# A change to a kernel

A Trainium2 kernel in raw Bass. Each change is traced through the code before it is run; then its result is given, and at the end why.

## The inputs

From the reference program:

~~~python
D_MODEL = 1024
BATCH = 1
SEQ = 512
DEPTH = 1
N_MIXERS = 2
N_META = 16
FOX_HEADS = 16
FOX_HEAD_DIM = D_MODEL // FOX_HEADS
FOX_Q_BLOCK = 128
HGRN_EXPAND = 128
HGRN_HEADS = D_MODEL // HGRN_EXPAND
HGRN_DK = HGRN_EXPAND
HGRN_DV = D_MODEL // HGRN_HEADS
HGRN_CHUNK = 64
FFN_HIDDEN = -(-8 * D_MODEL // (3 * 256)) * 256
N_FOX = (DEPTH + N_MIXERS - 1) // N_MIXERS
N_HGRN = DEPTH // N_MIXERS
EPS = 1e-6
GLA_HEADS = 4
GLA_DK = D_MODEL // 2 // GLA_HEADS
GLA_DV = D_MODEL // GLA_HEADS
GLA_GATE_RANK = 16
GLA_GATE_TAU = 16.0
GLA_CHUNK = 64
GLA_IN = 2 * GLA_HEADS * GLA_DK + GLA_HEADS * GLA_DV + GLA_GATE_RANK + GLA_HEADS * GLA_DV
MLA_HEADS = 8
MLA_NOPE = 128
MLA_ROPE = 64
MLA_V = D_MODEL // MLA_HEADS
MLA_Q_LORA = D_MODEL // 4
MLA_KV_LORA = D_MODEL // 8
MLA_IN = MLA_Q_LORA + MLA_KV_LORA + MLA_ROPE
MLA_SCALE = (MLA_NOPE + MLA_ROPE) ** -0.5
ROPE_THETA = 10000.0
Q_BLOCK = 128
MOE_GROUPS = 8
MOE_PER_GROUP = 8
MOE_EXPERTS = MOE_GROUPS * MOE_PER_GROUP
def setup_inputs(seed=0):
    out = dict(first_inputs(seed))
    for name, value in second_inputs(seed + 1).items():
        if name != "x":
            out[name + "_2"] = value
    return out
def setup_inputs(seed=0):
    import zlib
    import numpy as np
    out = dict(_drawn_inputs(seed))
    spreads = {}
    factors = {'attn_norm': 3.454, 'fox_q_norm': 5.936, 'fox_k_norm': 4.235, 'ffn_norm': 4.125}
    for name, (base, spread) in spreads.items():
        noise = np.random.default_rng([zlib.crc32(name.encode()), seed]).standard_normal(out[name].shape)
        drawn = base * np.exp(spread * noise) if base else spread * noise
        out[name] = __import__('jax').numpy.asarray(drawn.astype(out[name].dtype))
    for name, factor in factors.items():
        out[name] = (out[name] * factor).astype(out[name].dtype)
    return out
~~~

## The kernel

This version passes the check below. Parts that the changes do not touch are left out, as marked.

~~~python
from contextlib import ExitStack
import concourse.bass as bass
from concourse import mybir
F32 = mybir.dt.float32
F32R = mybir.dt.float32r
I32 = mybir.dt.int32
U32 = mybir.dt.uint32
ALU = mybir.AluOpType
ACT = mybir.ActivationFunctionType
AX = mybir.AxisListType.X
P = 128
EPS = 1e-6
NEG = -1e30
W_SLOTS = 2
CK_SLOTS = 4
# ... lines 16 to 21 left out
        self.eng, self.sem, self.n = eng, sem, 0
# ... lines 23 to 27 left out
    def link(self, ins):
        self.inc(ins)
        self.wait()
# ... lines 31 to 33 left out
def program(nc, x, meta_tokens, attn_norm, ffn_norm, final_norm, fox_w_in, fox_b_f, fox_q_norm, fox_k_norm,
            fox_w_out, ffn_w_in, ffn_w_out, attn_norm_2, ffn_norm_2, final_norm_2, gla_w_in, gla_w_gate,
            gla_b_gate, gla_out_norm, gla_w_o, moe_w_group, moe_w_expert, moe_w1, moe_w3, moe_w2, out):
    _, SEQ, D = x.shape
    META = meta_tokens.shape[0]
    T = SEQ // P
    KD = D // P
    HEADS = fox_b_f.shape[1]
    HD = D // HEADS
    HA = HD + 2
    FH = ffn_w_out.shape[1]
    FT = FH // P
    GH = 4
    GK = gla_w_gate.shape[2] // GH
    GV = gla_out_norm.shape[1]
    RANK = gla_w_gate.shape[1]
    QK = GH * GK
    CH = 64
# ... lines 52 to 65 left out
    with ExitStack() as ctx:
        def sb(name, cols, dt=F32):
            return ctx.enter_context(nc.sbuf_tensor(name, [P, cols], dt))
        def sem(name):
            return ctx.enter_context(nc.semaphore(name))
        ps = ctx.enter_context(nc.psum_tensor("ps", [P, 8 * 512], F32))
        def bank(b, n=1):
            return ps[:, b * 512:(b + n) * 512]
        def with_halves(name, cols, at, n):
            plain = sb(name, cols)
            return plain, nc.alloc_sbuf_tensor_at(name + "_halves", [P, n], F32R, offset=nc.sbuf_base - 4 * (cols - at))
        wring, wsplit = with_halves("wring", W_SLOTS * 4096 + CK_SLOTS * 1024, W_SLOTS * 4096, CK_SLOTS * 1024)
        big, bigr = with_halves("big", 16384, 0, 16384)
        xres_t = sb("xres", T * D)
        hT_t, hTr = with_halves("hT", KD * SEQ, 0, KD * SEQ)
        xn_t = sb("xn", T * D)
# ... lines 82 to 93 stand in the diff
        strict = sb("strict", P)
        ones = sb("ones", P)
        amask = sb("amask", P)
        gmask = sb("gmask", P)
        ss = sb("ss", 8)
        rstd = sb("rstd", 8)
        ssq = sb("ssq", 9 * HEADS)
        rsq = sb("rsq", 9 * HEADS)
        zf = sb("zf", 5 * HEADS)
# ... lines 103 to 107 left out
        rinv = sb("rinv", 64)
        decay = sb("decay", GH * NCH)
        ssg = sb("ssg", 3 * GH * T)
        half = sb("half", 2 * GH)
        alrT = xn_t[:, 0:SEQ]
        reset = xn_t[:, SEQ:2 * SEQ]
        xres = xres_t[:, :].rearrange("p (t d) -> p t d", t=T)
# ... lines 115 to 121 stand in the diff
        metan = big[0:META, D:2 * D]
        at = [0]
        def part(n):
            at[0] += n
            return arena[:, at[0] - n:at[0]]
        qa = [part(T * HA).rearrange("p (t d) -> p t d", t=T) for _ in range(2)]
        ka = [part(T * HA).rearrange("p (t d) -> p t d", t=T) for _ in range(2)]
        kam = [part(HA) for _ in range(2)]
        QT = [part(SEQ) for _ in range(2)]
        KT = [part(META + SEQ) for _ in range(2)]
        Pb = [part(META + SEQ) for _ in range(3)]
# ... lines 133 to 138 stand in the diff
        act_h = [bigr[:, f * SEQ:(f + 1) * SEQ] for f in range(FA)]
        act_l = [bigr[:, (FA + f) * SEQ:(FA + f + 1) * SEQ] for f in range(FA)]
        hTl_first = [bigr[:, (k // 2) * 4 * D + 3 * D + (k % 2) * SEQ:(k // 2) * 4 * D + 3 * D + (k % 2 + 1) * SEQ] for k in range(KD)]
        hTl_later = [bigr[:, 12288 + k * SEQ:12288 + (k + 1) * SEQ] for k in range(KD)]
        qT = big[:, 0:2048].rearrange("p (h s) -> p h s", h=GH)
        kT = big[:, 2048:4096].rearrange("p (h s) -> p h s", h=GH)
        gz = big[:, 4096:6144].rearrange("p (h s) -> p h s", h=GH)
# ... lines 146 to 155 left out
        s_w = [sem(f"weights_in_{i}") for i in range(W_SLOTS)]
        s_hi = sem("chunk_high_half")
        s_lo = sem("chunk_low_half")
        s_ck = sem("chunk_used")
        s_hf = sem("halves_summed")
        s_act = sem("hidden_split")
# ... lines 162 to 168 stand in the diff
        s_pool = sem("pool_self")
        s_ms = sem("mean_square_ready")
        s_pw = sem("root_taken")
        s_dve = sem("dve_self")
        s_act = sem("act_self")
        s_ss = sem("squares_summed")
        s_xn = sem("normed")
        s_tp = sem("transposed")
        s_tpA = sem("transposed_out_act")
        s_tpD = sem("transposed_out_dve")
        s_mB = sem("proj_done")
        s_eA = sem("proj_out_act")
        s_eD = sem("proj_out_dve")
        s_mg = sem("gate_proj_done")
# ... lines 183 to 186 left out
        s_rs = sem("head_rstd")
        s_hr = sem("head_roots")
# ... lines 189 to 257 left out
        W0 = fox_w_in[0].rearrange("(k p) n -> p k n", p=P)
        WO = fox_w_out[0].rearrange("(k p) n -> p k n", p=P)
        WI = ffn_w_in[0].rearrange("(k p) n -> p k n", p=P)
        W2 = ffn_w_out[0].rearrange("(k p) n -> p k n", p=P)
        WG = gla_w_in[0].rearrange("(k p) n -> p k n", p=P)
        WGO = gla_w_o[0].rearrange("(k p) n -> p k n", p=P)
        tiles, tile_at, tile_ready, tile_release = [], {}, {}, {}
        slot_count = [0] * W_SLOTS
# ... lines 266 to 272 stand in the diff
            view = wring[:, slot * 4096:slot * 4096 + k * cols].rearrange("p (k n) -> p k n", k=k)
            slot_count[slot] += 16 * len(parts)
            if release is None:
                chunk_at[name] = len(chunks)
                for c in range(k if cols == 512 else 1):
                    chunks.append((name, c) if cols == 512 else (name, None))
                    if ends is None or c < k - 1 and cols == 512:
                        n_ck[0] += 1
# ... lines 281 to 306 stand in the diff
        wo_end = len(chunks)
        n_ck[0] -= CK_SLOTS - 1
        n_out = 8
        halves = [(0, FA), (FA, FT)]
        out_tiles = {}
        for f0, f1 in halves:
# ... lines 313 to 315 left out
            for j in range(2):
                n_out += 4
                out_tiles[f0, j] = []
                for a in range(f0, f1, 8):
                    n = min(8, f1 - a)
                    add_tile(f"out{j}_{a}", 512, [(0, n, 0, W2[:, a:a + n, j * 512:(j + 1) * 512])],
                             ends=(s_mO, n_out) if a + n == f1 else None)
# ... lines 323 to 326 left out
        for name, c0, n in (("a", 2 * QK + D, 1), ("q", 0, 1), ("k", QK, 1), ("v", 2 * QK, 2), ("r", 2 * QK + D + RANK, 2)):
            for j in range(n):
# ... lines 329 to 333 left out
                cols = RANK if name == "a" else 512
                parts = [(0, KD, 0, WG[:, :, c0 + j * 512:c0 + j * 512 + cols])]
# ... lines 336 to 342 left out
        for j in range(2):
            add_tile(f"gwo{j}", 512, [(0, KD, 0, WGO[:, :, j * 512:(j + 1) * 512])],
                     ends=(s_mO, n_out + 4 * (j + 1)))
# ... lines 346 to 352 left out
        def chunk_views(c):
            name, k = chunks[c]
            src = tile_at[name] if k is None else tile_at[name][:, k, :]
            o = (c % CK_SLOTS) * 1024
            if k is None:
                n = src.shape[1] * src.shape[2]
                return (src,) + tuple(wsplit[:, o + i * 512:o + i * 512 + n].rearrange("p (k n) -> p k n", k=src.shape[1]) for i in range(2))
            return src, wsplit[:, o:o + 512], wsplit[:, o + 512:o + 1024]
        for end in (wo_end, ffn_end, len(chunks)):
            last_together(end)
# ... lines 363 to 369 stand in the diff
            if c == attn_end:
                act.wait_ge(s_mg, 2 * T)
            if c == gla_end:
                act.wait_ge(s_mr, 2 * T)
            act.copy(hi, src).then_inc(s_hi, 1)
        def low_half(pool, c):
            src, hi, lo = chunk_views(c)
            pool.wait_ge(s_hi, c + 1)
            pool.tensor_tensor(lo, src, hi, ALU.subtract).then_inc(s_lo, 1)
        F_ACT = [2 * KD - 1, 2 * KD + 5, 3 * KD + 1, 3 * KD + 5]
        F_POOL = [2 * KD + 4, 3 * KD, 3 * KD + 4]
# ... lines 381 to 385 left out
        def evacs(units, u):
            return sum(v[3] == units[u][3] for v in units[:u + 1])
# ... lines 388 to 446 left out
        sidx = sb("sidx", E_SLOTS, I32)
        @block.sync
        def _(sp):
            for t in range(T):
                sp.dma_start(xres[:, t, :], x[0, t * P:(t + 1) * P, :]).then_inc(s_x[t], 16)
            for w, (slot, dmas, release) in enumerate(tiles):
# ... lines 453 to 459 stand in the diff
                    sp.wait_ge(s_gu, last)
                for g, src in enumerate((W1, W3)):
                    sp.dma_start(w13[:, g, :, :].rearrange("p k n -> p (k n)"), src[e]).then_inc(s_e13[j], 16)
            def down_in(e, j, last=None):
                _, w2 = eslot(j)
                if last is not None:
                    sp.wait_ge(s_my, last)
                sp.dma_start(w2.rearrange("p k n -> p (k n)"), WW2[e]).then_inc(s_e2[j], 16)
# ... lines 468 to 470 left out
            sp.wait_ge(s_go, GH * T)
            sp.dma_start(rtw[:, :, 0:GROUPS], moe_w_group[0].rearrange("(k p) n -> p k n", p=P)).then_inc(s_rtw, 16)
            sp.dma_start(rtw[:, :, GROUPS:NR], moe_w_expert[0].rearrange("(k p) n -> p k n", p=P)).then_inc(s_rtw, 16)
# ... lines 474 to 476 left out
            sp.wait_ge(*tile_release["gwo0"])
            gate_up_in(2, 2)
            sp.wait_ge(*tile_release["gwo1"])
            gate_up_in(3, 3)
            sp.wait_ge(s_mO, out_done)
            gate_up_in(4, 4)
            gate_up_in(5, 5)
            sp.wait_ge(s_rt, 1)
            for e in range(2, 5):
                down_in(e, e)
            sp.wait_ge(s_hnd, 16 * T)
            sp.wait_ge(s_tab, 1)
# ... lines 489 to 494 left out
            sp.wait_ge(s_tabs, 2)
            n_over = sp.value_load(ovf_i[0:1, SPILL:SPILL + 1], min_val=0, max_val=SPILL)
            with sp.If(n_over > 0):
                with sp.Fori(0, n_over) as i:
                    sp.wait_ge(s_my, i + EXPERTS)
# ... lines 500 to 502 left out
            sp.wait_ge(s_fin, 1)
            for t in range(T):
                sp.wait_ge(s_fin, t + 1)
                sp.dma_start(out[0, t * P:(t + 1) * P, :], xres[:, t, :]).then_inc(s_out, 16)
            sp.wait_ge(s_out, 16 * T)
# ... lines 508 to 529 stand in the diff
                squared[0] += 1
                wait(act, s_ss, n - 1)
# ... lines 532 to 553 stand in the diff
                act.activation(scr[n % 2][0:rows, :], src, ACT.Square).then_inc(s_sqh, 1)
            def proj_out(tile):
                for u, (name, j, t, eng) in enumerate(unitsB):
                    if eng == "A" and (name, j) == tile:
# ... lines 558 to 590 stand in the diff
                act.wait_ge(s_qkt, 3 * h + i + 1)
                if h >= 2 and i == 0:
                    act.wait_ge(s_S, T * (h - 1))
                dst, gain, n = ((QT[h % 2][0:HA, :], qgain, SEQ), (KT[h % 2][0:HA, META:META + SEQ], kgain, SEQ),
                                (KT[h % 2][0:HA, 0:META], kgain, META))[i]
                act.activation(dst, bank(QB)[0:HA, 0:n], ACT.Copy, scale=gain[0:HA, :]).then_inc(s_qkA, 1)
# ... lines 597 to 604 left out
            def pt_out(s):
# ... lines 606 to 610 left out
                act.copy(PT[s % 2][:, P:P * (i + 2)], ps[:, PTB + P:PTB + P * (i + 2)]).then_inc(s_ptA, 1)
            act.wait_ge(s_rs, 9)
# ... lines 613 to 622 left out
            for t in range(T):
                act.wait_ge(s_eg, T + t + 1)
                act.activation(qkvg[:, t, 3 * D:], qkvg[:, t, 3 * D:], ACT.Sigmoid).then_inc(s_sig, 1)
# ... lines 626 to 652 left out
            def gla_proj_out(kind):
                for u, (name, j, t, eng) in enumerate(unitsG):
                    if name == kind:
                        act.wait_ge(s_mG, u + 1)
                        if name == "q":
                            act.activation(qT[:, t, :], bank(u % 8), ACT.Copy, scale=float(GK) ** -0.5).then_inc(s_gA, 1)
                        else:
                            act.activation(gz[:, t, :], bank(u % 8), ACT.Identity, bias=bgate[:, t:t + 1]).then_inc(s_gA, 1)
            def factors(h):
                act.wait_ge(s_gdv, 3 * h + 1)
                act.activation(tmp1, tmp1, ACT.Exp).then_inc(s_gac, 1)
                act.wait_ge(s_gac, 7 * h + 1)
                act.activation(tmp1, tmp1, ACT.Ln, bias=1.0).then_inc(s_gac, 1)
# ... lines 666 to 668 left out
                act.activation(Ex[0], D1, ACT.Exp, scale=1 / TAU).then_inc(s_gac, 1)
                act.activation(Ex[1], D1, ACT.Exp, scale=-1 / TAU).then_inc(s_gac, 1)
                act.activation(Ex[2], gg[:, h, :], ACT.Exp, scale=1 / TAU).then_inc(s_gac, 1)
                act.activation(Ex[3], D2, ACT.Exp, scale=1 / TAU).then_inc(s_gac, 1)
                act.activation(decay[:, h * NCH:(h + 1) * NCH].rearrange("p (c a) -> p c a", a=1),
                               gg[:, h, :].rearrange("p (c s) -> p c s", c=NCH)[:, :, CH - 1:CH],
                               ACT.Exp, scale=1 / TAU).then_inc(s_gac, 1)
# ... lines 676 to 683 left out
            for h in range(GH):
                act.wait_ge(s_gU, 2 * h + 1)
                act.copy(kst[:, h, :, :], bank(h).rearrange("p (t d) -> p t d", t=T)).then_inc(s_kst, 1)
# ... lines 687 to 707 left out
            act.activation(xw[:, T:2 * T], xw[:, T:2 * T], ACT.Exp).then_inc(s_rte, 1)
            def xT_out(b, j):
                act.wait_ge(s_mx1, b + 1)
                wait(act, s_gu, b - 1)
                act.copy(xeT[j % 2].rearrange("p k c -> p (k c)"), bank(j % 2)[:, 0:KD * C]).then_inc(s_mxA, 1)
# ... lines 713 to 717 left out
            def y_out(b, j):
# ... lines 719 to 721 left out
                act.copy(ye[j % 2][:, 0:512], bank(6 + j % 2)[0:C, :]).then_inc(s_myA, 1)
# ... lines 723 to 739 left out
            with act.If(n_over > 0):
                with act.Fori(0, n_over) as i:
                    act.wait_ge(s_mx1, i + (EXPERTS + 1))
                    act.copy(xeT[0].rearrange("p k c -> p (k c)"), bank(0)[:, 0:KD * C]).then_inc(s_mxA, 1)
# ... lines 744 to 748 left out
                    act.copy(ye[0][:, 0:512], bank(6)[0:C, :]).then_inc(s_myA, 1)
# ... lines 750 to 753 left out
        def _(pe):
            def transposes(n, ready, added=0):
                if added:
                    pe.wait_ge(s_res, added)
                for t in range(T):
                    pe.wait_ge(*ready(t))
                    for k in range(KD):
                        last = pe.transpose(bank(k)[:, t * P:(t + 1) * P], xn[:, t, k * P:(k + 1) * P], ident[:, :])
# ... lines 762 to 768 stand in the diff
                return pe.matmul(out, lhs[0], rhs[0], start=False, stop=stop)
            def chunk(name, k):
                c = chunk_at[name] + (k or 0)
                pe.wait_ge(s_lo, c + 1)
                return chunk_views(c)[1:]
# ... lines 774 to 813 stand in the diff
                for t in range(T):
                    o = b[:, t * H:(t + 1) * H]
                    pe.matmul(o, ones[0:META, :], zf[0:META, T * H:(T + 1) * H], start=True, stop=False)
                    for j in range(t):
                        pe.matmul(o, ones[:, :], zf[:, j * H:(j + 1) * H], start=False, stop=False)
# ... lines 819 to 840 stand in the diff
            banks_free(unitsB, s_eA, s_eD)
            NS = HEADS * T
            def qk(h, i):
                if i == 0:
                    pe.wait_ge(s_stage, h + 1)
# ... lines 846 to 883 left out
            def gate_step(s):
# ... lines 885 to 894 left out
                if k == KD - 1:
                    last.then_inc(s_mg, 1)
# ... lines 897 to 932 left out
            def out_projection(n, name):
                for j in range(2):
                    output_sums(j, [(f"{name}{j}", k, (hTh[k], hTl_later[k]), (lambda k=k: halves_ready(n, k)) if j == 0 else lambda: None)
                                    for k in range(KD)],
                                lambda: pe.wait_ge(s_tpD, KD * (n + 1) + 1) if j else None, together=j == 1)
# ... lines 938 to 995 left out
            for c in range(NCH):
                t, r = divmod(c, 2)
                rows = slice(r * CH, (r + 1) * CH)
                for h in range(GH):
# ... lines 1000 to 1005 left out
                    if r == 0:
                        if t >= 2:
                            pe.wait_ge(s_go, (t - 2) * GH + (h | 1) + 1)
                        last = pe.matmul(o, atm[:, h, t, :], gv[:, t, h * GV:(h + 1) * GV], start=(h % 2 == 0), stop=False,
                                         skip_group_check=True)
# ... lines 1011 to 1062 left out
            def A(b, j, n):
# ... lines 1064 to 1139 left out
        def _(dve):
# ... lines 1141 to 1145 left out
            def tp_out(n, gain):
                for k in range(KD):
                    dve.wait_ge(s_tpA, KD * n + k + 1)
                    lo = (hTl_later if n else hTl_first)[k]
                    if gain is not None:
                        dve.scalar_tensor_tensor(out=lo, in0=bank(k), scalar=gain[:, k:k + 1], in1=hTh[k], op0=ALU.mult,
                                                 op1=ALU.subtract).then_inc(s_tpD, 1)
                    else:
                        dve.tensor_tensor(lo, bank(k), hTh[k], ALU.subtract).then_inc(s_tpD, 1)
            def whole_hT(lows, which=range(KD)):
                for k in which:
                    dve.tensor_tensor(hT[:, k, :], hTh[k], lows[k], ALU.add).then_inc(s_hf, 1)
            def normed_tile(t, n_ss):
# ... lines 1159 to 1189 stand in the diff
                    dve.wait_ge(s_eD, evacs(unitsB, u))
                    dve.scalar_tensor_tensor(out=zt[:, :], in0=zf[:, :], scalar=-1.0, in1=zf[:, :], op0=ALU.mult, op1=ALU.min).then_inc(s_lf, 1)
                    dve.wait_ge(s_lf, 3)
                    dve.scalar_tensor_tensor(out=zf[:, :], in0=zf[:, :], scalar=0.0, in1=zt[:, :], op0=ALU.min, op1=ALU.subtract).then_inc(s_lf, 1)
                elif name == "c":
                    n = T * H
                    me.link(dve.memset(cc[:, :], 0.0))
                    dve.tensor_copy(cc[:, 0:n], b[:, 0:n])
# ... lines 1198 to 1203 stand in the diff
                        dve.tensor_reduce(ssq[0:rows, n * H:(n + 1) * H], scr[n % 2][0:rows, :].rearrange("p (h d) -> p h d", h=H),
                                          AX, ALU.add).then_inc(s_rs, 1)
                    dve.wait_ge(s_rs, 9)
                    dve.tensor_scalar(ssq[:, :], ssq[:, :], 1.0 / HD, EPS, ALU.mult, ALU.add).then_inc(s_rs, 1)
                    dve.wait_ge(s_hr, 2)
                    me.link(dve.tensor_tensor(newton, rsq[:, :], rsq[:, :], ALU.mult))
# ... lines 1210 to 1221 stand in the diff
                i = s % T
                n = META + P * (i + 1)
                dve.wait_ge(s_S, s + 1)
                me.link(dve.tensor_tensor(sbank(s, n - P, n), sbank(s, n - P, n), amask[:, :], ALU.add))
                me.link(dve.tensor_reduce(mxn[:, s:s + 1], sbank(s, 0, n), AX, ALU.max))
                dve.tensor_scalar(mxn[:, 64 + s:65 + s], mxn[:, s:s + 1], -1.0, None, ALU.mult).then_inc(s_mx, 1)
            def attn_out(s):
# ... lines 1229 to 1231 left out
                dve.tensor_scalar(xn[:, i, h * HD:(h + 1) * HD], bank(OB)[:, 0:HD], rinv[:, s:s + 1], None, ALU.mult).then_inc(s_o, 1)
            def gate_out(g):
                j, t = divmod(g, T)
                dve.wait_ge(s_mg, g + 1)
                dve.tensor_copy(qkvg[:, t, 3 * D + j * 512:3 * D + (j + 1) * 512], bank(GB)).then_inc(s_eg, 1)
# ... lines 1237 to 1250 left out
            for t in range(T):
                dve.wait_ge(s_sig, t + 1)
                dve.tensor_tensor(xn[:, t, :], xn[:, t, :], qkvg[:, t, 3 * D:], ALU.mult).then_inc(s_og, 1)
# ... lines 1254 to 1264 left out
            def norm_tile(n_ss, n_res):
                def norm(t):
                    dve.wait_ge(s_res, n_res + T + t + 1)
                    dve.wait_ge(s_ss, n_ss + t + 1)
                    rms_scale(rstd[:, t:t + 1], ss[:, t:t + 1], D)
                    dve.tensor_scalar(xn[:, t, :], xres[:, t, :], rstd[:, t:t + 1], None, ALU.mult).then_inc(s_xn, 1)
# ... lines 1271 to 1273 left out
            def hidden_values(f0, f1):
                for f in range(f0, f1):
# ... lines 1276 to 1280 left out
                    dve.tensor_tensor(act_l[f - f0], prod[f % 2], act_h[f - f0], ALU.subtract).then_inc(s_act, 1)
            def second_input(t):
                dve.wait_ge(s_row, 16)
                dve.wait_ge(s_res, 16 + T + t + 1)
                dve.wait_ge(s_ss, 10 + NORMS.index((0, t)))
# ... lines 1286 to 1296 left out
            def gla_proj_out(kind, jj):
                for u, (name, j, t, eng) in enumerate(unitsG):
# ... lines 1299 to 1302 left out
                    if name == "a":
                        dve.tensor_copy(alrT[0:RANK, :], b[0:RANK, :]).then_inc(s_gD, 1)
# ... lines 1305 to 1521 left out
            def mean_square(t):
                dve.wait_ge(s_ss, 21 + t + 1)
# ... lines 1524 to 1537 left out
        def _(pool):
# ... lines 1539 to 1561 left out
            pool.memset(ss[:, 7:8], 0.0).then_inc(s_cst, 1)
            rooted = Count(pool, s_pw)
            def root(v):
                pool.wait_ge(s_ms, rooted.n + 1)
                rooted.inc(pool.tensor_tensor(v, v, half[0:v.shape[0], 0:v.shape[1]], ALU.pow))
# ... lines 1567 to 1574 stand in the diff
            low_halves(0, attn_end)
            H = HEADS
            pool.wait_ge(s_rs, 9)
            for b in range(2):
                me.inc(pool.memset(qa[b][:, :, HD:HD + 1], 1.0))
                me.inc(pool.memset(ka[b][:, :, HD + 1:HA], 1.0))
                me.inc(pool.memset(kam[b][0:META, HD + 1:HA], 1.0))
            me.wait()
            pool.wait_ge(s_hr, 3)
# ... lines 1584 to 1588 left out
            for h in range(H):
# ... lines 1590 to 1600 left out
                pool.tensor_copy(kam[b][0:META, HD:HD + 1], ncc[0:META, T * H + h:T * H + h + 1]).then_inc(s_stage, 1)
# ... lines 1602 to 1608 left out
            pool.dma_start(gainrow[:, :], ffn_norm_2.to_broadcast([P, D])).then_inc(s_row2, 16)
            pool.wait_ge(s_tp, KD * 4 + 1)
# ... lines 1611 to 1613 left out
            ends = [ffn_end + c for c in F_POOL] + [gla_end]
            for h in range(GH):
                low_halves(ends[h - 1] if h else ffn_end + CK_SLOTS, ends[h])
                if h == 0:
                    pool.wait_ge(s_gD, evacs(unitsG, kl))
# ... lines 1619 to 1623 left out
            for t in range(T):
                pool.wait_ge(s_er, 2 * t + 2)
                v = gr[:, t, :].rearrange("p (h n) -> p h n", h=GH)
                pool.tensor_tensor(v, v, outn[:, :].unsqueeze(1).to_broadcast([P, GH, GV]), ALU.mult).then_inc(s_gr, 1)
# ... lines 1628 to 1633 left out
            pool.dma_start(gainrow[:, :], final_norm_2.rearrange("(a n) -> a n", a=1).to_broadcast([P, D])).then_inc(s_row2, 16)
            pool.wait_ge(s_tp, KD * 5 + 1)
            small = dict(base=0, allow_small_or_imprecise_dtypes=True)
# ... lines 1637 to 1726 left out
def kernel(**inputs):
# ... lines 1728 to 1733 left out
    for name in _INS:
        a = _np.ascontiguousarray(inputs[name])
        arrays[f"in_{name}_dram"] = a
        args.append(nc.dram_tensor(f"in_{name}_dram", a.shape, _mybir.dt.from_np(a.dtype), kind="ExternalInput").ap())
    args.append(nc.dram_tensor("out_0_dram", inputs["x"].shape, _mybir.dt.float32, kind="ExternalOutput").ap())
# ... lines 1739 to 1741 left out
~~~

## The check

Each version is built for the chip and then run in the instruction-level simulator with its race detector on. The run must end, and the outputs must be finite and agree with the reference within bounds. A version can fail by a data race, a semaphore race, a deadlock, NaN or inf, wrong values, a read of memory that it has not written, or a refusal by the build. The simulator fills memory that was never written with NaN and refuses most reads of bytes that still belong to an earlier tile. The race detector takes semaphore waits and drains, with what follows from them, as order. Queue order serves between TensorE's matmuls and transposes, except in the row-tile case below; on another engine it does not order a compute instruction's write after an earlier compute instruction's read, whatever the distance. It also counts as data races, when nothing orders them, two engines on one PSUM bank and 32-partition quadrant, reads included; two matmuls from different row tiles of one tiling mode into one bank and quadrant; and two Pool instructions in which different Q7 cores both read or both write the same 16 partitions, the cores being counted from each operand's start partition. A wait on an engine's compute instruction covers its earlier compute instructions. Most reads of SBUF or PSUM bytes last written under another tensor's name are refused, padding included.

## Change 1, to the kernel above

~~~diff
--- before.py
+++ after.py
@@ -82,12 +82,12 @@
         mkv = sb("mkv", 2 * D)
         arena, hTm2 = with_halves("arena", 6144, 3328, 2 * KD * META)
         gainrow = sb("gainrow", D)
-        gcols = sb("gcols", 3 * KD)
+        NGAIN = 3 * KD + GH + 2
+        gcol = sb("gcol", NGAIN)
+        gcols, bgate = gcol[:, 0:3 * KD], gcol[:, 3 * KD:3 * KD + GH]
+        qgain, kgain = gcol[:, NGAIN - 2:NGAIN - 1], gcol[:, NGAIN - 1:NGAIN]
         outn = sb("outn", GV)
-        qgain = sb("qgain", 1)
-        kgain = sb("kgain", 1)
         bf = sb("bf", HEADS)
-        bgate = sb("bgate", GH)
         wgate = sb("wgate", QK)
         ident = sb("ident", P)
         tri = sb("tri", P)
@@ -115,7 +115,7 @@
         hT = wring[:, W_SLOTS * 4096:].rearrange("p (k s) -> p k s", k=KD)
         hTh = [hTr[:, k * SEQ:(k + 1) * SEQ] for k in range(KD)]
         xn = xn_t[:, :].rearrange("p (t d) -> p t d", t=T)
-        hTm = big[:, 2 * D:2 * D + KD * META].rearrange("p (k s) -> p k s", k=KD)
+        hTm = arena[:, 3584:3584 + KD * META].rearrange("p (k s) -> p k s", k=KD)
         hTm_h, hTm_l = (hTm2[:, i * KD * META:(i + 1) * KD * META].rearrange("p (k s) -> p k s", k=KD) for i in range(2))
         qkvg = big[:, :].rearrange("p (t n) -> p t n", t=T)
         metax = big[0:META, 0:D]
@@ -133,6 +133,8 @@
         PT = [part(5 * P) for _ in range(2)]
         scr = [arena[:, 4096:5120], arena[:, 5120:6144]]
         newton = arena[:, 4096:4096 + 9 * HEADS]
+        gain_rows = arena[0:NGAIN, 0:P]
+        fT = arena[0:HEADS, 1536:1536 + SEQ]
         sg = [arena[:, 0:512], arena[:, 512:1024]]
         prod = [arena[:, 1024:1536], arena[:, 1536:2048]]
         FA = FT // 4 * 2 + 2
@@ -162,7 +164,11 @@
         s_x = [sem(f"x_in_{t}") for t in range(T)]
         s_meta = sem("meta_in")
         s_small = sem("small_in")
-        s_gain = sem("first_gain_in")
+        s_first = sem("first_weights_in")
+        s_gz = sem("gain_rows_zeroed")
+        s_gin = sem("gain_rows_in")
+        s_gT = sem("gain_rows_transposed")
+        s_gain = sem("gain_columns_ready")
         s_row = sem("gainrow_in")
         s_row2 = sem("later_gainrow_in")
         s_cst = sem("constants_made")
@@ -266,7 +272,7 @@
         chunks, chunk_at = [], {}
         released = []
         n_ck = [0]
-        def add_tile(name, cols, parts, release=None, ends=None):
+        def add_tile(name, cols, parts, release=None, ends=None, hold=None):
             w = len(tiles)
             slot = w % W_SLOTS
             k = max(a + n for a, n, _, _ in parts)
@@ -281,26 +287,28 @@
                         released.append((s_ck, n_ck[0]))
                     else:
                         released.append(ends)
-                release = (s_lo, len(chunks))
+                release = hold or (s_lo, len(chunks))
             tiles.append((slot, [(view[:, a:a + n, c:c + s.shape[2]], s) for a, n, c, s in parts], release))
             tile_at[name], tile_ready[name], tile_release[name] = view, (s_w[slot], slot_count[slot]), release
         unitsB = []
-        for name, c0, n in (("k", D, 2), ("q", 0, 2), ("f", 4 * D, 1), ("v", 2 * D, 2), ("g", 3 * D, 2)):
-            for j in range(n):
-                if name == "f":
-                    unitsB.append((name, j, 0, "D"))
-                elif name == "v" and j == 1:
-                    unitsB.append(("c", 0, 0, "D"))
-                if name != "f":
-                    for t in range(T + (name in "kv")):
-                        if name != "g":
-                            unitsB.append((name, j, t, "AD"[t % 2]))
-                cols = HEADS if name == "f" else 512
-                parts = [(0, KD, 0, W0[:, :, c0 + j * 512:c0 + j * 512 + cols])]
-                if name == "g":
-                    add_tile(f"{name}{j}", cols, parts, release=(s_mg, T * (j + 1)))
-                else:
-                    add_tile(f"{name}{j}", cols, parts, ends=(s_mB, len(unitsB)))
+        for name, j in (("k", 0), ("f", 0), ("k", 1), ("q", 0), ("q", 1), ("v", 0), ("v", 1), ("g", 0), ("g", 1)):
+            c0 = {"q": 0, "k": D, "v": 2 * D, "g": 3 * D, "f": 4 * D}[name] + j * 512
+            cols = HEADS if name == "f" else 512
+            parts = [(0, KD, 0, W0[:, :, c0:c0 + cols])]
+            if name == "f":
+                unitsB += [("f", 0, 0, "D"), ("ft", 0, 0, "D")]
+                add_tile("f0", cols, parts, ends=(s_mB, len(unitsB) - 1))
+            elif name == "g":
+                add_tile(f"{name}{j}", cols, parts, release=(s_mg, T * (j + 1)))
+            else:
+                unitsB += [(name, j, t, "AD"[t % 2]) for t in range(T)]
+                ends = (s_mB, len(unitsB))
+                if name in "kv":
+                    unitsB.append((name, j, T, "A"))
+                add_tile(f"{name}{j}", cols, parts, ends=ends, hold=(s_mB, len(unitsB)) if name in "kv" else None)
+            if (name, j) == ("k", 1):
+                unitsB.append(("c", 0, 0, "D"))
+        first_of = {v[:2]: u for u, v in reversed(list(enumerate(unitsB)))}
         attn_end = len(chunks)
         for j in range(2):
             add_tile(f"wo{j}", 512, [(0, KD, 0, WO[:, :, j * 512:(j + 1) * 512])], ends=(s_mO, 4 * (j + 1)))
@@ -363,7 +371,9 @@
         def high_half(act, c):
             name, k = chunks[c]
             src, hi, _ = chunk_views(c)
-            if c == chunk_at[name]:
+            if c == 0:
+                act.wait_ge(s_first, 16)
+            elif c == 4 or c == chunk_at[name] and name != "k0":
                 act.wait_ge(*tile_ready[name])
             if c >= CK_SLOTS:
                 act.wait_ge(*released[c - CK_SLOTS])
@@ -453,7 +463,16 @@
                 if w >= W_SLOTS:
                     sp.wait_ge(*tiles[w - W_SLOTS][2])
                 for dst, src in dmas:
-                    sp.dma_start(dst, src).then_inc(s_w[slot], 16)
+                    if w == 0:
+                        for k in range(0, KD, 4):
+                            sp.dma_start(dst[:, k:k + 4, :], src[:, k:k + 4, :]).then_inc(s_w[slot] if k else s_first, 16)
+                    else:
+                        sp.dma_start(dst, src).then_inc(s_w[slot], 16)
+                if w == W_SLOTS - 1:
+                    sp.dma_start(bf[:, :], fox_b_f.to_broadcast([P, HEADS])).then_inc(s_small, 16)
+                    sp.dma_start(outn[:, :], gla_out_norm.to_broadcast([P, GV])).then_inc(s_small, 16)
+                    sp.dma_start(wgate[0:RANK, :], gla_w_gate[0]).then_inc(s_small, 16)
+                    sp.dma_start(gainrow[:, :], final_norm.rearrange("(a n) -> a n", a=1).to_broadcast([P, D])).then_inc(s_row, 16)
             def gate_up_in(e, j, last=None):
                 w13, _ = eslot(j)
                 if last is not None:
@@ -508,22 +527,17 @@
         @block.scalar
         def _(act):
             me = Count(act, s_act)
-            small = [
-                (gcols[:, KD:2 * KD], ffn_norm[0].rearrange("(k p) -> p k", p=P)),
-                (gcols[:, 2 * KD:3 * KD], attn_norm_2[0].rearrange("(k p) -> p k", p=P)),
-                (qgain[0:HD, :], fox_q_norm.rearrange("a p -> p a")),
-                (kgain[0:HD, :], fox_k_norm.rearrange("a p -> p a")),
-                (bgate[:, :], gla_b_gate[0].rearrange("(k p) -> p k", p=P)),
-                (bf[:, :], fox_b_f.to_broadcast([P, HEADS])),
-                (outn[:, :], gla_out_norm.to_broadcast([P, GV])),
-                (wgate[0:RANK, :], gla_w_gate[0]),
-            ]
             act.dma_start(metax, meta_tokens).then_inc(s_meta, 16)
-            with nc.allow_non_contiguous_dma("small gains, once"):
-                act.dma_start(gcols[:, 0:KD], attn_norm[0].rearrange("(k p) -> p k", p=P)).then_inc(s_gain, 16)
-                for dst, src in small:
-                    act.dma_start(dst, src).then_inc(s_small, 16)
-            act.dma_start(gainrow[:, :], final_norm.rearrange("(a n) -> a n", a=1).to_broadcast([P, D])).then_inc(s_row, 16)
+            act.wait_ge(s_gz, 1)
+            rows = 0
+            for v, n in ((attn_norm, KD), (ffn_norm, KD), (attn_norm_2, KD), (gla_b_gate, GH)):
+                act.dma_start(gain_rows[rows:rows + n, :], v[0].rearrange("(k p) -> k p", p=P)).then_inc(s_gin, 16)
+                rows += n
+            act.dma_start(gain_rows[rows:rows + 1, 0:HD], fox_q_norm).then_inc(s_gin, 16)
+            act.dma_start(gain_rows[rows + 1:rows + 2, 0:HD], fox_k_norm).then_inc(s_gin, 16)
+            act.wait_ge(s_gz, 2)
+            act.activation(scr[1][0:1, 0:1], zf[0:1, 0:1], ACT.Square).then_inc(s_gz, 1)
+            act.wait_ge(s_gz, 3)
             squared = [0]
             def squares(n, t, src, rows=P):
                 n = squared[0]
@@ -532,22 +546,23 @@
                 act.activation(scr[n % 2][0:rows, :], src, ACT.Square, accum_out=ss[0:rows, t:t + 1]).then_inc(s_ss, 1)
             def tp_out(n, gain):
                 for k in range(KD) if n < 5 else range(0, KD, 2):
-                    act.wait_ge(s_tp, KD * n + (n > 0) + k + 1)
+                    if n == 0 and k in (4, 6):
+                        high_half(act, k // 2)
+                    act.wait_ge(s_tp, KD * n + 1 + k + 1)
                     act.activation(hTh[k] if n < 5 else hT[:, k, :], bank(k), ACT.Copy,
                                    scale=gain[:, k:k + 1] if gain is not None else 1.0).then_inc(s_tpA, 1)
             def high_halves(first, end, before):
                 for c in range(first, end):
                     before(c)
                     high_half(act, c)
+            act.wait_ge(s_meta, 16)
+            squares(0, T, metax, META)
             for t in range(T):
                 act.wait_ge(s_x[t], 16)
                 squares(0, t, xres[:, t, :])
-            act.wait_ge(s_meta, 16)
-            squares(0, T, metax, META)
-            high_halves(0, CK_SLOTS, lambda c: None)
-            act.wait_ge(s_gain, 16)
+            high_halves(0, 2, lambda c: None)
+            act.wait_ge(s_gain, 2)
             tp_out(0, gcols[:, 0:KD])
-            act.wait_ge(s_small, 16 * len(small))
             def headsq(n, src, rows=P):
                 if n >= 2:
                     act.wait_ge(s_rs, n - 1)
@@ -558,33 +573,36 @@
                         act.wait_ge(s_mB, u + 1)
                         o = {"q": 0, "k": D, "v": 2 * D}[name] + j * 512
                         if t == T:
-                            act.copy(mkv[0:META, o - D:o - D + 512], bank(u % 8)[0:META, :]).then_inc(s_eA, 1)
+                            for g in range(4):
+                                last = act.copy(mkv[0:META, o - D + g * P:o - D + (g + 1) * P], bank(u % 8)[32 * g:32 * g + META, 0:P])
+                            last.then_inc(s_eA, 1)
                         else:
                             act.copy(qkvg[:, t, o:o + 512], bank(u % 8)).then_inc(s_eA, 1)
-            q_end = chunk_at["f0"] - 1
+            v_at = chunk_at["v0"]
             def before_chunk(c):
                 for tile in (("k", 0), ("k", 1), ("q", 0), ("q", 1), ("v", 0)):
                     if chunk_at[f"{tile[0]}{tile[1]}"] + KD - 1 + CK_SLOTS == c:
                         proj_out(tile)
-                n = c - (q_end + CK_SLOTS + 1)
-                if n == 1:
+                if c == chunk_at["k1"] + KD - 1:
                     act.wait_ge(s_lf, 1)
                     act.activation(zt[:, :], zt[:, :], ACT.Exp).then_inc(s_lf, 1)
                     act.wait_ge(s_lf, 2)
                     act.activation(zt[:, :], zt[:, :], ACT.Ln, bias=1.0).then_inc(s_lf, 1)
+                n = c - (v_at + CK_SLOTS)
                 if n == 0:
-                    act.wait_ge(s_eA, sum(v[3] == "A" and v[0] in "qk" for v in unitsB))
-                    act.wait_ge(s_eD, sum(v[3] == "D" and v[0] in "qk" for v in unitsB))
-                n = c - (q_end + CK_SLOTS + 4)
+                    act.wait_ge(s_eA, evacs(unitsB, first_of["q", 1] + 2))
+                    act.wait_ge(s_eD, evacs(unitsB, first_of["q", 1] + 3))
                 if 0 <= n < 2 * T:
                     headsq(n, qkvg[:, n % T, n // T * D:(n // T + 1) * D])
                 elif n == 2 * T:
                     headsq(n, mkv[0:META, 0:D], META)
+                if c == attn_end - 1:
+                    act.wait_ge(s_rs, 10)
+                    act.activation(rsq[:, :], ssq[:, :], ACT.Ln).then_inc(s_hr, 1)
+                    act.wait_ge(s_hr, 1)
+                    act.activation(rsq[:, :], rsq[:, :], ACT.Exp, scale=-0.5).then_inc(s_hr, 1)
             high_halves(CK_SLOTS, attn_end, before_chunk)
-            act.wait_ge(s_rs, 10)
-            act.activation(rsq[:, :], ssq[:, :], ACT.Ln).then_inc(s_hr, 1)
-            act.wait_ge(s_hr, 1)
-            act.activation(rsq[:, :], rsq[:, :], ACT.Exp, scale=-0.5).then_inc(s_hr, 1)
+            act.wait_ge(s_small, 16 * 3)
             proj_out(("v", 1))
             NS = HEADS * T
             def qk_out(h, i):
@@ -762,7 +780,7 @@
                         if t == T - 1:
                             last.then_inc(s_tp, 1)
             def halves_ready(n, k):
-                pe.wait_ge(s_tpD, KD * n + (n > 0) + min(KD, k + 4) if n else KD + 1)
+                pe.wait_ge(s_tpD, KD * n + 1 + min(KD, k + 4 if n else k + 1))
             def three(out, lhs, rhs, start, stop):
                 pe.matmul(out, lhs[1], rhs[0], start=start, stop=False)
                 pe.matmul(out, lhs[0], rhs[1], start=False, stop=False)
@@ -774,40 +792,67 @@
             def cut(halves, a, b):
                 return tuple(v[:, a:b] for v in halves)
             pe.wait_ge(s_cst, 1)
-            transposes(0, lambda t: (s_xn, t + 1))
-            pe.wait_ge(s_xn, T + 1)
+            pe.wait_ge(s_gin, 16 * 6)
+            pe.transpose(bank(6)[:, 0:NGAIN], gain_rows, ident[0:NGAIN, 0:NGAIN]).then_inc(s_gT, 1)
+            pe.wait_ge(s_xn, 1)
+            for k in range(KD):
+                last = pe.transpose(bank(7)[:, k * META:(k + 1) * META], metan[:, k * P:(k + 1) * P], ident[0:META, 0:META])
+            last.then_inc(s_tp, 1)
             pe.wait_ge(s_tpD, 1)
-            for k in range(KD):
-                last = pe.transpose(bank(0)[:, k * META:(k + 1) * META], metan[:, k * P:(k + 1) * P], ident[0:META, 0:META])
-            last.then_inc(s_tp, 1)
+            transposes(0, lambda t: (s_xn, t + 2))
             def free(units, u, sA, sD):
                 if u >= 8:
                     v = u - 8
                     pe.wait_ge(sA if units[v][3] == "A" else sD, evacs(units, v))
             def project(units, first, name, j, n, hTl, moving, sA, sD, done):
-                mine = [u for u, v in enumerate(units) if v[:2] == (name, j)]
+                mine = [u for u, v in enumerate(units) if v[:2] == (name, j) and v[2] < T]
                 tile = ("g" if n else "") + f"{name}{j}"
                 for k in range(KD):
                     w = chunk(tile, k)
-                    if first:
-                        halves_ready(n, k)
                     for u in mine:
                         t = units[u][2]
+                        if first and (k == 0 or t == 0):
+                            halves_ready(0, max(k, t))
                         if k == 0:
                             free(units, u, sA, sD)
-                        x = ((hTh[k][:, t * P:(t + 1) * P], hTl[k][:, t * P:(t + 1) * P]) if t < T else
-                             (hTm_h[:, k, :], hTm_l[:, k, :]))
                         if moving:
-                            last = three(bank(u % 8)[0:P if t < T else META, :], x, w, k == 0, k == KD - 1)
+                            last = three(bank(u % 8), (hTh[k][:, t * P:(t + 1) * P], hTl[k][:, t * P:(t + 1) * P]), w, k == 0, k == KD - 1)
                         else:
                             last = three(bank(u % 8), cut(w, t * P, (t + 1) * P), (hTh[k], hTl[k]), k == 0, k == KD - 1)
                         if k == KD - 1:
                             last.then_inc(done, 1)
                     if k < KD - 1:
                         last.then_inc(s_ck, 1)
+                    if (tile, k) == ("k1", 1):
+                        forget_by_token()
+            def meta_rows(name, j):
+                u = first_of[name, j] + T
+                free(unitsB, u, s_eA, s_eD)
+                for k in range(KD):
+                    for g in range(4):
+                        last = pe.matmul(bank(u % 8)[32 * g:32 * g + META, 0:P], hTm[:, k, :], tile_at[f"{name}{j}"][:, k, g * P:(g + 1) * P],
+                                         start=(k == 0), stop=(k == KD - 1), skip_group_check=True)
+                last.then_inc(s_mB, 1)
+            def forget_by_head():
+                u = first_of["f", 0]
+                w = chunk("f0", None)
+                free(unitsB, u, s_eA, s_eD)
+                free(unitsB, u + 1, s_eA, s_eD)
+                for k in range(KD):
+                    three(bank((u + 1) % 8)[0:META, T * HEADS:(T + 1) * HEADS], (hTm_h[:, k, :], hTm_l[:, k, :]),
+                          tuple(v[:, k, :] for v in w), k == 0, k == KD - 1)
+                for k in range(KD):
+                    last = three(bank(u % 8)[0:HEADS, :], tuple(v[:, k, :] for v in w), (hTh[k], hTl_first[k]), k == 0, k == KD - 1)
+                last.then_inc(s_mB, 1)
+            def forget_by_token():
+                u = first_of["ft", 0]
+                pe.wait_ge(s_eD, evacs(unitsB, u - 1))
+                for t in range(T):
+                    last = pe.transpose(bank(u % 8)[:, t * HEADS:(t + 1) * HEADS], fT[:, t * P:(t + 1) * P], ident[0:HEADS, 0:HEADS])
+                last.then_inc(s_mB, 1)
             def cumulated():
                 pe.wait_ge(s_lf, 4)
-                u = [v[0] for v in unitsB].index("c")
+                u = first_of["c", 0]
                 free(unitsB, u, s_eA, s_eD)
                 b = bank(u % 8)
                 H = HEADS
@@ -819,22 +864,15 @@
                     pe.matmul(o, tri[:, :], zf[:, t * H:(t + 1) * H], start=False, stop=True)
                 pe.matmul(b[0:META, T * H:(T + 1) * H], tri[0:META, 0:META], zf[0:META, T * H:(T + 1) * H],
                           start=True, stop=True).then_inc(s_mB, 1)
-            for name, j in (("k", 0), ("k", 1), ("q", 0), ("q", 1), ("f", 0), ("v", 0), ("c", 0), ("v", 1)):
+            for name, j in (("k", 0), ("f", 0), ("k", 1), ("c", 0), ("q", 0), ("q", 1), ("v", 0), ("v", 1)):
                 if name == "c":
                     cumulated()
-                    continue
-                if name != "f":
+                elif name == "f":
+                    forget_by_head()
+                else:
                     project(unitsB, (name, j) == ("k", 0), name, j, 0, hTl_first, True, s_eA, s_eD, s_mB)
-                    continue
-                u = [v[0] for v in unitsB].index("f")
-                w = chunk("f0", None)
-                free(unitsB, u, s_eA, s_eD)
-                for t in range(T + 1):
-                    for k in range(KD):
-                        x = (hTh[k][:, t * P:(t + 1) * P], hTl_first[k][:, t * P:(t + 1) * P]) if t < T else (hTm_h[:, k, :], hTm_l[:, k, :])
-                        last = three(bank(u % 8)[0:P if t < T else META, t * HEADS:(t + 1) * HEADS], x,
-                                     tuple(v[:, k, :] for v in w), k == 0, k == KD - 1)
-                last.then_inc(s_mB, 1)
+                    if name in "kv":
+                        meta_rows(name, j)
             def banks_free(units, sA, sD):
                 pe.wait_ge(sA, sum(v[3] == "A" for v in units))
                 pe.wait_ge(sD, sum(v[3] == "D" for v in units))
@@ -1159,31 +1197,34 @@
                 dve.wait_ge(s_ss, n_ss)
                 rms_scale(rstd[:, t:t + 1], ss[:, t:t + 1], D)
                 dve.tensor_scalar(xn[:, t, :], xres[:, t, :], rstd[:, t:t + 1], None, ALU.mult).then_inc(s_xn, 1)
-            for t in range(T):
-                normed_tile(t, t + 1)
-            dve.wait_ge(s_ss, T + 1)
+            dve.memset(gain_rows, 1.0).then_inc(s_gz, 1)
+            dve.memset(zf[:, :], 0.0).then_inc(s_gz, 1)
+            me.link(dve.memset(ssq[:, :], 1.0))
+            dve.wait_ge(s_ss, 1)
             rms_scale(rstd[0:META, T:T + 1], ss[0:META, T:T + 1], D)
             dve.tensor_scalar(metan, metax, rstd[0:META, T:T + 1], None, ALU.mult).then_inc(s_xn, 1)
-            dve.wait_ge(s_gain, 16)
-            tp_out(0, gcols[:, 0:KD])
-            dve.wait_ge(s_tp, KD + 1)
-            me.link(dve.tensor_tensor(hTm, bank(0)[:, 0:KD * META].rearrange("p (k s) -> p k s", k=KD),
+            dve.wait_ge(s_gT, 1)
+            dve.tensor_copy(gcol[:, :], bank(6)[:, 0:NGAIN]).then_inc(s_gain, 1)
+            dve.wait_ge(s_gain, 1)
+            dve.tensor_scalar(qgain[0:HD, :], qgain[0:HD, :], float(HD) ** -0.5, None, ALU.mult).then_inc(s_gain, 1)
+            dve.wait_ge(s_tp, 1)
+            me.link(dve.tensor_tensor(hTm, bank(7)[:, 0:KD * META].rearrange("p (k s) -> p k s", k=KD),
                                       gcols[:, 0:KD].unsqueeze(2).to_broadcast([P, KD, META]), ALU.mult))
             me.link(dve.tensor_copy(hTm_h, hTm))
             dve.tensor_tensor(hTm_l, hTm, hTm_h, ALU.subtract).then_inc(s_tpD, 1)
+            for t in range(T):
+                normed_tile(t, t + 2)
+            tp_out(0, gcols[:, 0:KD])
             H = HEADS
-            me.link(dve.memset(zf[:, :], 0.0))
-            me.link(dve.memset(ssq[:, :], 1.0))
-            dve.wait_ge(s_small, 16 * 8)
-            me.link(dve.memset(qgain[HD:P, :], 1.0))
-            me.link(dve.memset(kgain[HD:P, :], 1.0))
-            me.link(dve.tensor_scalar(qgain[0:HD, :], qgain[0:HD, :], float(HD) ** -0.5, None, ALU.mult))
             for u, (name, j, t, eng) in enumerate(unitsB):
                 if eng != "D":
                     continue
                 dve.wait_ge(s_mB, u + 1)
                 b = bank(u % 8)
                 if name == "f":
+                    dve.tensor_copy(fT, b[0:H, :]).then_inc(s_eD, 1)
+                elif name == "ft":
+                    dve.wait_ge(s_small, 16 * 3)
                     dve.tensor_tensor(zf[0:META, T * H:], b[0:META, T * H:(T + 1) * H], bf[0:META, :], ALU.add)
                     dve.tensor_tensor(zf[:, 0:T * H].rearrange("p (t h) -> p t h", t=T), b[:, 0:T * H].rearrange("p (t h) -> p t h", t=T),
                                       bf[:, :].unsqueeze(1).to_broadcast([P, T, H]), ALU.add).then_inc(s_eD, 1)
@@ -1198,6 +1239,10 @@
                     dve.tensor_copy(cc[0:META, n:], b[0:META, n:n + H]).then_inc(s_eD, 1)
                     dve.wait_ge(s_eD, evacs(unitsB, u))
                     dve.tensor_scalar(ncc[:, :], cc[:, :], -1.0, None, ALU.mult).then_inc(s_c, 1)
+                else:
+                    o = {"q": 0, "k": D, "v": 2 * D}[name] + j * 512
+                    dve.tensor_copy(qkvg[:, t, o:o + 512], b).then_inc(s_eD, 1)
+                if (name, j, t) == ("q", 1, T - 1):
                     for n in range(9):
                         rows = P if n < 8 else META
                         dve.wait_ge(s_sqh, n + 1)
@@ -1210,12 +1255,6 @@
                     me.link(dve.tensor_tensor(newton, newton, ssq[:, :], ALU.mult))
                     me.link(dve.tensor_scalar(newton, newton, -0.5, 1.5, ALU.mult, ALU.add))
                     dve.tensor_tensor(rsq[:, :], rsq[:, :], newton, ALU.mult).then_inc(s_hr, 1)
-                else:
-                    o = {"q": 0, "k": D, "v": 2 * D}[name] + j * 512
-                    if t == T:
-                        dve.tensor_copy(mkv[0:META, o - D:o - D + 512], b[0:META, :]).then_inc(s_eD, 1)
-                    else:
-                        dve.tensor_copy(qkvg[:, t, o:o + 512], b).then_inc(s_eD, 1)
             NS = HEADS * T
             dve.wait_ge(s_cst, 1)
             def rowmax(s):
@@ -1567,8 +1606,8 @@
             def row_roots():
                 for t in range(T):
                     root(rstd[:, t:t + 1])
+            root(rstd[0:META, T:T + 1])
             row_roots()
-            root(rstd[0:META, T:T + 1])
             def low_halves(first, end):
                 for c in range(first, end):
                     low_half(pool, c)
~~~

### Trace

1. Hunks in order.
 - Buffers: `gcol` (30 columns) replaces gcols, qgain, kgain and bgate (24+1+1+4 = 30). `hTm` moves to arena 3584..3712. New views are `gain_rows` (arena rows 0..29, columns 0..127) and `fT` (arena rows 0..15, columns 1536..2047).
 - Semaphores: s_first, s_gz, s_gin, s_gT; s_gain is reused.
 - Tiles: `add_tile` gains `hold`; unitsB is reordered, and meta units move to their own matmuls.
 - `high_half`: new waits for k0.
 - SP: k0 is loaded in two DMAs, and bf, outn, wgate and gainrow are issued from here.
 - Act: gain rows by DMA, a warm-up Square, meta squares first, high halves 2 and 3 inside `tp_out`, meta evacuation in four copies, head roots at c = attn_end-1.
 - PE: gain transpose in bank 6, meta transpose in bank 7, `meta_rows`, `forget_by_head`, `forget_by_token`.
 - DVE: start reordered, `ft` branch, head reductions after q1. Pool: meta root first.

2. unitsB by index: k0 0-3, meta 4, f 5, ft 6, k1 7-10, meta 11, c 12, q0 13-16, q1 17-20, v0 21-24, meta 25, v1 26-29, meta 30. Does PE raise s_mB in this order? k0 gives 1-4, `meta_rows` 5, f 6. `forget_by_token` runs inside k1 at k=1, giving 7; k1's own come at k=7, giving 8-11. Then meta 12, c 13. The order matches the indices. f0's end is `len(unitsB) - 1` = 6, right.

3. Gains. DVE memsets all 30 rows to 1.0 (s_gz 1), and act waits for that before its DMAs. Rows are 8+8+8+4 = 28, then q at 28 and k at 29, which matches `gcol` columns 0-7, 8-15, 16-23, 24-27, 28, 29. There are six DMAs and PE waits for 96. Are qgain rows 64.. defined? They come from the 1.0 fill, since only `0:HD` is loaded. DVE copies bank 6, waits s_gain 1, scales, and raises s_gain to 2; act waits for 2.

4. s_gz has increments from two engines. DVE gives 1 and 2, act gives 3 only after waiting for 2, so no wait has two possible sources. The warm-up writes scr[1], and act waits for 3 before `squares`. It reads zf, which is memset at s_gz 2.

5. Start order. Meta is squared first (s_ss 1), then tile t gives t+2; `normed_tile(t, t + 2)` agrees. s_xn: meta 1, tile t gives t+2; `transposes` waits for t+2. Pool roots meta first, matching DVE's `rms_scale` order. s_tp: meta 1, then 1+k+1, as `tp_out` waits. PE reuses banks 6 and 7 only after `pe.wait_ge(s_tpD, 1)`, which comes after DVE's reads of both.

6. Does project k0 write bank t while `tp_out` still reads it? At k=0, t=3 `halves_ready(0, 3)` asks s_tpD ≥ 1+4. That is DVE's read of bank 3, itself behind act's. At k=7 it asks 9, so banks 4, 5, 6 and 7 are free for units 4, 5, 6 and 7. The literal 0 in that call would be weak for a later caller with `first` true; those call lines are left out. The filter `v[2] < T` keeps GLA's q and k units if their index is 0..3, as `qT[:, t, :]` with four heads suggests.

7. First weights. Chunks 0-3 lie in rows k 0-3, covered by s_first 16. c=4 waits for s_w[0] ≥ 16, raised by the second DMA alone. Chunks 1-3 follow c=0 on act. Pool's low half goes through s_hi.

8. Chunks: k0 0-7, f0 8, k1 9-16, q0 17-24, q1 25-32, v0 33-40, v1 41-48, attn_end 49. Is there a cycle?
 - c=9 needs k1's DMA, which waits for s_mB 5: `meta_rows` k0 needs only chunks 0-7.
 - c=11 runs proj_out k0, needing s_mB 5.
 - c=12 needs s_mB 6, from f with chunk 8.
 - c=16 waits for s_lf 1: PE's ft needs chunks 9 and 10, unit 8's bank (eA for unit 0, done at c=11), and fT from DVE (s_eD 3 = k0 t1, k0 t3, f). DVE's s_small 48 comes from three SP DMAs issued after tile 1. It closes.

9. Later trips. q1's DMA waits for s_mB 12, whose meta unit 11 needs unit 3's evacuation. `cumulated` needs s_lf 4 and unit 4's evacuation, both after c=16. c=20, 28 and 36 evacuate k1, q0 and q1. c=37 waits for eA through unit 19 and eD through 20, all finishable with chunks up to 32. Squares run at c=37..45, v0 goes out at c=44 (meta unit 25 needs unit 17, out at c=36).

10. DVE now sits in the head block after unit 20, before v0 t1. It waits for s_hr 2, given by act at c=48 after s_rs 10; s_rs 9 needs s_sqh 9 from c=45. Does act reach c=48? c=47 needs PE at v1 k=2, and v1 units 26-29 need units 18, 19, 20 and 21: the first three come before the block, unit 21 is act's at c=44. Meta 30 needs unit 22, after the block, when act has passed c=48. No cycle.

11. `meta_rows`: four groups in one bank, each in its own quadrant 0/32/64/96 with M=16, and each starts at k=0. The Trainium skill's PSUM page makes the `first_mm` clear per bank and written quadrant, so interleaved groups do not clear each other. All use K=128, hence no differing row tiles. Operands are plain F32 (`hTm`, raw tile), written by DVE before s_tpD 1 and by DMA behind s_lo. `hold` keeps the tile until s_mB 5, 12, 26 or 31. Act reads 16 rows from 32g; four copies fill mkv's 512 columns, the last increment covering earlier ones.

12. ft bank 6: meta sums go to columns 64..79, then transposes to 0..63. A start clears bits, not data, so the finished sums remain. PE's transposes wait for s_eD, behind s_mB 6, so K=16 and K=128 instructions are separated too. In DVE's `ft`, zf is written over a memset ordered by act's chain.

13. Arena reuse. hTm2 spans 3328..3584, so `hTm` starts just past it, under the arena name. Parts: qa/ka/kam to 1188, QT to 2212, KT to 3268, Pb from 3268. Pool's qa memsets follow s_rs 9, after s_gT. QT is written by act after PE's later `s_qkt`, behind the fT reads. Pb's writing lines are left out; attention work follows act's wait for s_mB 31, which ends PE's reads of `hTm`.

14. Removed waits. Act's and DVE's s_small 128 became 48, covering bf, outn and wgate; the gain columns go through s_gain. A wait for the old totals in lines left out cannot be checked. Meta units were on "A" before too, since T % 2 = 0.

15. No printed line shows a fault. The riskiest new access is PE's early write of banks 0-3 while `tp_out` still runs, closed by `halves_ready(0, max(k, t))`. Next come the column-tiled meta matmuls, closed by their separate quadrants. The forecast is a pass, with some risk left in the builder's view of those operands and in unseen waits.

Verdict before the run: it passes the check (chance of passing: 77 in 100).

### Result

The version passed the check. It also gave the right result on a Trainium2 chip.

## Why change 1 passed

A near version failed with a data race:

~~~text
RaceCondition: Single-core race (core 0)
READ(big_halves_50) without proper synchronization with prior op WRITE(big_halves_50) which is DVE instruction #463, but this READ is only synchronized with DVE instructions through #461.
Prior Instruction I-9032 : DVE TensorTensor wait:S[dve_self]>=209 out=[dt.float32r@big_halves_50_set+10752:[[16384, 128], [1, 512]]] in=[dt.float32@arena_set+1536:[[6144, 128], [1, 512]], dt.float32r@big_halves_50_set+4608:[[16384, 128], [1, 512]]] op=AluOpType.subtract  update:S[act_self]++1
[cut]
~~~

From that version to this one:

~~~diff
--- before.py
+++ after.py
@@ -537,5 +537,6 @@
             act.dma_start(gain_rows[rows + 1:rows + 2, 0:HD], fox_k_norm).then_inc(s_gin, 16)
             act.wait_ge(s_gz, 2)
-            me.link(act.activation(scr[1][0:1, 0:1], zf[0:1, 0:1], ACT.Square))
+            act.activation(scr[1][0:1, 0:1], zf[0:1, 0:1], ACT.Square).then_inc(s_gz, 1)
+            act.wait_ge(s_gz, 3)
             squared = [0]
             def squares(n, t, src, rows=P):
~~~

The weakest place is the warm-up Square on ScalarE. It now ends in `.then_inc(s_gz, 1)` and `act.wait_ge(s_gz, 3)`; `s_gz` is new, and its other two increments are DVE's memsets, which act awaits first.

The near version used `me.link(...)`, with `me = Count(act, s_act)`. The code binds `s_act` twice: first `sem("hidden_split")`, later `sem("act_self")`. So DVE's `dve.tensor_tensor(act_l[f - f0], prod[f % 2], act_h[f - f0], ALU.subtract).then_inc(s_act, 1)` also increments `act_self`. The message shows this: I-9032 is a subtract with `update:S[act_self]++1`. Its output offset 10752 is (12 + 9) · 512, which is `act_l[9]`, and its input offset 4608 is 9 · 512.

One extra count from act lets a wait counting hidden values pass one value early. That fits a READ ordered only through DVE instruction #461 when #463 made the write. The message does not name the reader; it is likely a PE matmul, whose waits on `s_act` are left out. The rule, that a wait counts increments and not their source, comes from the code and message. The passing version leaves `act_self` without the warm-up's count.

The trace in hindsight. The forecast was right. Step 4 comes nearest: it shows that act adds to `s_gz` only after waiting for 2, and that nobody else can make it 3. It does not say why `s_gz` was needed: no step sees that `s_act` is bound twice and that `me` counts on the hidden values' semaphore. Step 15 instead names the early PE write of banks 0-3 as the riskiest place; that is sound, with `halves_ready(0, 3)` asking for 5, but it is not where the near version broke. One detail is false: step 9 puts both of `cumulated`'s needs after c=16, but unit 4 is k0's meta unit, which `proj_out` evacuates at c=11; only `s_lf` 4 comes from c=16 on, so the finding of no cycle stands. Steps 6, 13 and 14 rest partly on left-out lines (GLA calls, Pb's writers, old `s_small` totals). The pass settles these, and the builder's view of the quadrant matmuls, for the simulator; the chip run gave the right result.

To carry over. When a change adds an increment through a self-counting helper, check which semaphore object its Python name finally holds, and whether another engine's waits count absolute values on that same semaphore.
